# RMS-norm statistics in the tail of the kernel (PLE norm and final norm): how the squares are summed, handed to the column mean, and timed

A Trainium2 kernel in Tile, reviewed for correctness before it was run.

## The reference

~~~python
import functools
import jax, jax.numpy as jnp
from jax import lax
import numpy as np
D_MODEL = 1024
BATCH = 1
SEQ = 1024
DEPTH = 1
DEC_BATCH = 1
DEC_SEQ = 64
PAST_LEN = 1024
CHUNK = 64
N_HEADS = 16
HEAD_DIM = 64
D_ATT = N_HEADS * HEAD_DIM
D_CONV = D_MODEL
CONV_W = 31
N_PAST_CHUNKS = 8
ATT_PAST = N_PAST_CHUNKS * CHUNK
REL_CLIP = 128
D_FF = 2816
FFN_W = 3
PLE_DIM = 256
N_IN = 2 * D_CONV + 3 * D_ATT + 2 * D_MODEL
SPLITS = [D_CONV, 2 * D_CONV, 2 * D_CONV + D_ATT, 2 * D_CONV + 2 * D_ATT, 2 * D_CONV + 3 * D_ATT]
EPS = 1e-6
NEG_INF = -1e30
kernel_name = "streaming_conformer_hybrid_step"
def rms_norm(x, g):
    xf = x.astype(jnp.float32)
    y = xf * lax.rsqrt(jnp.mean(xf * xf, axis=-1, keepdims=True) + EPS)
    return (y * g.astype(jnp.float32)).astype(x.dtype)
def layer_norm(x, g, b):
    xf = x.astype(jnp.float32)
    mu = jnp.mean(xf, axis=-1, keepdims=True)
    var = jnp.mean(jnp.square(xf - mu), axis=-1, keepdims=True)
    y = (xf - mu) * lax.rsqrt(var + EPS)
    return (y * g.astype(jnp.float32) + b.astype(jnp.float32)).astype(x.dtype)
def causal_dwconv(x, hist, w, b):
    xe = jnp.concatenate([hist, x], axis=1)
    width, c = w.shape
    y = lax.conv_general_dilated(xe, w[:, None, :], window_strides=(1,), padding="VALID",
                                 dimension_numbers=("NWC", "WIO", "NWC"), feature_group_count=c)
    return y + b, xe[:, xe.shape[1] - (width - 1):]
def rel_bias(table, dist):
    return table[:, jnp.clip(dist, -REL_CLIP, REL_CLIP) + REL_CLIP].astype(jnp.float32)
def band_attention_prompt(q, k, v, rel_table):
    b, s, h, dh = q.shape
    nc = s // CHUNK
    n_band = N_PAST_CHUNKS + 1
    pad = ((0, 0), (ATT_PAST, 0), (0, 0), (0, 0))
    kc = jnp.pad(k, pad).reshape(b, nc + N_PAST_CHUNKS, CHUNK, h, dh)
    vc = jnp.pad(v, pad).reshape(b, nc + N_PAST_CHUNKS, CHUNK, h, dh)
    band_k = jnp.concatenate([kc[:, o:o + nc] for o in range(n_band)], axis=2)
    band_v = jnp.concatenate([vc[:, o:o + nc] for o in range(n_band)], axis=2)
    qc = q.reshape(b, nc, CHUNK, h, dh)
    sc = jnp.einsum("bnqhd,bnkhd->bnhqk", qc, band_k).astype(jnp.float32) * (dh ** -0.5)
    kj = jnp.arange(n_band * CHUNK)
    sc = sc + rel_bias(rel_table, jnp.arange(CHUNK)[:, None] + ATT_PAST - kj[None, :])[None, None]
    kpos = jnp.arange(nc)[:, None] * CHUNK - ATT_PAST + kj[None, :]
    sc = jnp.where((kpos >= 0)[None, :, None, None, :], sc, NEG_INF)
    pr = jax.nn.softmax(sc, axis=-1).astype(v.dtype)
    o = jnp.einsum("bnhqk,bnkhd->bnqhd", pr, band_v).reshape(b, s, h * dh)
    keep = min(ATT_PAST, s)
    return o, k[:, s - keep:], v[:, s - keep:]
def band_attention_sample(q, k, v, rel_table, cache_k, cache_v):
    b, t, h, dh = q.shape
    l = cache_k.shape[1]
    ks = jnp.concatenate([cache_k, k], axis=1)
    vs = jnp.concatenate([cache_v, v], axis=1)
    sc = jnp.einsum("bqhd,bkhd->bhqk", q, ks).astype(jnp.float32) * (dh ** -0.5)
    sc = sc + rel_bias(rel_table, jnp.arange(t)[:, None] + l - jnp.arange(l + t)[None, :])[None]
    pr = jax.nn.softmax(sc, axis=-1).astype(v.dtype)
    o = jnp.einsum("bhqk,bkhd->bqhd", pr, vs).reshape(b, t, h * dh)
    return o, ks[:, t:], vs[:, t:]
def trunk_layer(x, p, conv_hist, ffn_hist, attend, prm):
    (norm_mix, w_in, conv_dw, conv_dw_b, conv_ln_g, conv_ln_b, w_conv_out, rel_table, w_att_out,
     b_gate, w_out, norm_ffn, w_ffn_up, ffn_dw, ffn_dw_b, w_ffn_down, norm_ple, w_ple_gate, w_ple_proj) = prm
    b, t, _ = x.shape
    h = rms_norm(x, norm_mix)
    glu_a, glu_b, q, k, v, gates = jnp.split(h @ w_in, SPLITS, axis=-1)
    u = glu_a * jax.nn.sigmoid(glu_b)
    c, conv_state = causal_dwconv(u, conv_hist, conv_dw, conv_dw_b)
    c = jax.nn.silu(layer_norm(c, conv_ln_g, conv_ln_b)) @ w_conv_out
    shp = (b, t, N_HEADS, HEAD_DIM)
    a, k_state, v_state = attend(q.reshape(shp), k.reshape(shp), v.reshape(shp), rel_table)
    a = a @ w_att_out
    g = jax.nn.sigmoid(gates + b_gate)
    x = x + (g[..., :D_MODEL] * c + g[..., D_MODEL:] * a) @ w_out
    h = rms_norm(x, norm_ffn)
    up, gate = jnp.split(h @ w_ffn_up, 2, axis=-1)
    up, ffn_state = causal_dwconv(up, ffn_hist, ffn_dw, ffn_dw_b)
    x = x + (jax.nn.gelu(up, approximate=False) * gate) @ w_ffn_down
    h = rms_norm(x, norm_ple)
    x = x + jax.nn.sigmoid(h @ w_ple_gate) * (p @ w_ple_proj)
    return x, k_state, v_state, conv_state, ffn_state
def setup_inputs(seed: int = 0) -> dict:
    key = jax.random.key(seed)
    ks = iter(jax.random.split(key, 40))
    def nrm(shape, scale=1.0):
        return jax.random.normal(next(ks), shape, jnp.float32) * scale
    def gain(shape):
        return 1.0 + nrm(shape, 0.01)
    l_cache = min(ATT_PAST, PAST_LEN)
    return {
        "x_prompt": nrm((BATCH, SEQ, D_MODEL)),
        "x_sample": nrm((DEC_BATCH, DEC_SEQ, D_MODEL)),
        "p_prompt": nrm((DEPTH, BATCH, SEQ, PLE_DIM)),
        "p_sample": nrm((DEPTH, DEC_BATCH, DEC_SEQ, PLE_DIM)),
        "cache_att_k": nrm((DEPTH, DEC_BATCH, l_cache, N_HEADS, HEAD_DIM)),
        "cache_att_v": nrm((DEPTH, DEC_BATCH, l_cache, N_HEADS, HEAD_DIM)),
        "state_conv": nrm((DEPTH, DEC_BATCH, CONV_W - 1, D_CONV), 0.5),
        "state_ffn_conv": nrm((DEPTH, DEC_BATCH, FFN_W - 1, D_FF)),
        "norm_mix": gain((DEPTH, D_MODEL)),
        "w_in": nrm((DEPTH, D_MODEL, N_IN), D_MODEL ** -0.5),
        "conv_dw": nrm((DEPTH, CONV_W, D_CONV), CONV_W ** -0.5),
        "conv_dw_b": nrm((DEPTH, D_CONV), 0.01),
        "conv_ln_g": gain((DEPTH, D_CONV)),
        "conv_ln_b": nrm((DEPTH, D_CONV), 0.01),
        "w_conv_out": nrm((DEPTH, D_CONV, D_MODEL), D_CONV ** -0.5),
        "rel_table": nrm((DEPTH, N_HEADS, 2 * REL_CLIP + 1), 0.1),
        "w_att_out": nrm((DEPTH, D_ATT, D_MODEL), D_ATT ** -0.5),
        "b_gate": nrm((DEPTH, 2 * D_MODEL), 0.01),
        "w_out": nrm((DEPTH, D_MODEL, D_MODEL), D_MODEL ** -0.5),
        "norm_ffn": gain((DEPTH, D_MODEL)),
        "w_ffn_up": nrm((DEPTH, D_MODEL, 2 * D_FF), D_MODEL ** -0.5),
        "ffn_dw": nrm((DEPTH, FFN_W, D_FF), FFN_W ** -0.5),
        "ffn_dw_b": nrm((DEPTH, D_FF), 0.01),
        "w_ffn_down": nrm((DEPTH, D_FF, D_MODEL), D_FF ** -0.5),
        "norm_ple": gain((DEPTH, D_MODEL)),
        "w_ple_gate": nrm((DEPTH, D_MODEL, D_MODEL), D_MODEL ** -0.5),
        "w_ple_proj": nrm((DEPTH, PLE_DIM, D_MODEL), PLE_DIM ** -0.5),
        "norm_final": gain((D_MODEL,)),
    }
def reference(x_prompt, x_sample, p_prompt, p_sample, cache_att_k, cache_att_v, state_conv, state_ffn_conv,
              norm_mix, w_in, conv_dw, conv_dw_b, conv_ln_g, conv_ln_b, w_conv_out, rel_table, w_att_out,
              b_gate, w_out, norm_ffn, w_ffn_up, ffn_dw, ffn_dw_b, w_ffn_down, norm_ple, w_ple_gate,
              w_ple_proj, norm_final):
    xp, xs = x_prompt, x_sample
    bp = xp.shape[0]
    zero_conv = jnp.zeros((bp, CONV_W - 1, D_CONV), xp.dtype)
    zero_ffn = jnp.zeros((bp, FFN_W - 1, D_FF), xp.dtype)
    kp_l, vp_l, cp_l, fp_l, ks_l, vs_l, cs_l, fs_l = [], [], [], [], [], [], [], []
    for i in range(DEPTH):
        prm = (norm_mix[i], w_in[i], conv_dw[i], conv_dw_b[i], conv_ln_g[i], conv_ln_b[i], w_conv_out[i],
               rel_table[i], w_att_out[i], b_gate[i], w_out[i], norm_ffn[i], w_ffn_up[i], ffn_dw[i],
               ffn_dw_b[i], w_ffn_down[i], norm_ple[i], w_ple_gate[i], w_ple_proj[i])
        xp, kp, vp, cp, fp = trunk_layer(xp, p_prompt[i], zero_conv, zero_ffn, band_attention_prompt, prm)
        attend_s = functools.partial(band_attention_sample, cache_k=cache_att_k[i], cache_v=cache_att_v[i])
        xs, ksn, vsn, csn, fsn = trunk_layer(xs, p_sample[i], state_conv[i], state_ffn_conv[i], attend_s, prm)
        kp_l.append(kp); vp_l.append(vp); cp_l.append(cp); fp_l.append(fp)
        ks_l.append(ksn); vs_l.append(vsn); cs_l.append(csn); fs_l.append(fsn)
    y_prompt = rms_norm(xp, norm_final)
    y_sample = rms_norm(xs, norm_final)
    new_k_prompt = jnp.stack(kp_l)
    new_v_prompt = jnp.stack(vp_l)
    new_conv_prompt = jnp.stack(cp_l)
    new_ffn_prompt = jnp.stack(fp_l)
    new_k_sample = jnp.stack(ks_l)
    new_v_sample = jnp.stack(vs_l)
    new_conv_sample = jnp.stack(cs_l)
    new_ffn_sample = jnp.stack(fs_l)
    return (y_prompt, y_sample, new_k_prompt, new_v_prompt, new_conv_prompt, new_ffn_prompt,
            new_k_sample, new_v_sample, new_conv_sample, new_ffn_sample)
_first_inputs = setup_inputs
def setup_inputs(seed=0):
    import zlib
    import numpy as np
    out = dict(_first_inputs(seed))
    spreads = {}
    factors = {'norm_mix': 5.587,
     'conv_dw_b': 8.0,
     'conv_ln_g': 8.0,
     'conv_ln_b': 8.0,
     'rel_table': 8.0,
     'b_gate': 8.0,
     'norm_ffn': 5.523,
     'ffn_dw_b': 8.0,
     'norm_ple': 8.0,
     'norm_final': 6.222}
    for name, (base, spread) in spreads.items():
        noise = np.random.default_rng([zlib.crc32(name.encode()), seed]).standard_normal(out[name].shape)
        drawn = base * np.exp(spread * noise) if base else spread * noise
        out[name] = __import__('jax').numpy.asarray(drawn.astype(out[name].dtype))
    for name, factor in factors.items():
        out[name] = (out[name] * factor).astype(out[name].dtype)
    return out
_narrow_inputs = setup_inputs
def setup_inputs(seed=0):
    out = dict(_narrow_inputs(seed))
    wider = {'conv_ln_g': 6.5,
     'conv_ln_b': 6.02,
     'b_gate': 3.49,
     'norm_ffn': 4.6,
     'ffn_dw_b': 4.44,
     'norm_ple': 12.0,
     'w_ple_gate': 3.09,
     'norm_final': 7.03}
    for name, times in wider.items():
        mean = out[name].mean()
        out[name] = (mean + times * (out[name] - mean)).astype(out[name].dtype)
    return out
_drawn_inputs = setup_inputs
def setup_inputs(seed=0):
    import zlib
    import numpy as np
    out = dict(_drawn_inputs(seed))
    spreads = {}
    factors = {}
    for name, (base, spread) in spreads.items():
        noise = np.random.default_rng([zlib.crc32(name.encode()), seed]).standard_normal(out[name].shape)
        drawn = base * np.exp(spread * noise) if base else spread * noise
        out[name] = __import__('jax').numpy.asarray(drawn.astype(out[name].dtype))
    for name, factor in factors.items():
        out[name] = (out[name] * factor).astype(out[name].dtype)
    return out
~~~

## The kernel before

This version passed the check below.

Parts that the change does not touch are left out, as marked.

~~~python
from contextlib import ExitStack
import numpy as np
import concourse.bass as bass
import concourse.tile as tile
from concourse import mybir
from concourse._compat import with_exitstack
F32 = mybir.dt.float32
F32R = mybir.dt.float32r
AF = mybir.ActivationFunctionType
ALU = mybir.AluOpType
PSUM = bass.MemoryType.PSUM
DRAM = bass.MemoryType.DRAM
P = 128
D = 1024
KT = 8
SEQ = 1024
SMP = 64
T = SEQ + SMP
DFF = 2816
NF = DFF // P
NH = 16
PAST = 512
CW = 31
EPS = 1e-6
BIG = 1e30
GR = [(0, 384), (384, 384), (768, 320)]
CW_S = 2 * (CW - 1) + SEQ
UW = 1152
CCOL = SEQ + (CW - 1) + SMP
CGR = [(0, 384), (384, 384), (768, CCOL - 768)]
UPW = 2 + SEQ + 2 + SMP
PAIR = 2184
KW = SEQ + PAST + SMP
RATIO = 0.46
ROWS = (0, 1, 2, 3)
HT = T // 2
GQ = [(272 * i, 272) for i in range(4)]
LAG = (1, 1, 4)
HDVE = {0: (1, 2, 3, 4), 1: (0, 1, 2, 4, 6), 2: (0, 2, 4, 6)}
WARM = 14
SUMS = {0: [(0, (0, 2, 4, 6)), (0, (1, 3, 5, 7))], 1: [(1, (0, 1, 2, 3, 4)), (0, (5, 6, 7))],
        2: [(1, (0, 1, 2, 3, 6)), (0, (4, 5, 7))]}
SQ = {-1: [(1, 0), (1, 1), (1, 2)], 0: [(1, 3)], 1: [(1, 4)], 2: [(1, 5), (1, 6)], 3: [(1, 7)], 6: [(2, 0)],
      7: [(2, 1)], 8: [(2, 2)], 9: [(2, 3), (2, 4)], 10: [(2, 5)], 11: [(2, 6), (2, 7)]}
ADD = {0: [(1, 1)], 1: [(1, 2)], 2: [(1, 3), (1, 4)], 3: [(1, 6)], 5: [(1, 7)], 8: [(2, 1), (2, 2)],
       10: [(2, 3)], 11: [(2, 5), (2, 6)], 12: [(2, 7)]}
COL = {5: [(1, 0), (1, 1)], 13: [(2, 0), (2, 1)]}
TOT = COL
SPR = {6: 1, 14: 2}
EV = (2, 3)
W2 = (6, 6)
PCOLS = {}
_o = 0
for _n, _c in (("norm_mix", 8), ("conv_dw", 8 * CW), ("conv_dw_b", 8), ("conv_ln_g", 8), ("conv_ln_b", 8),
               ("b_gate", 16), ("norm_ffn", 8), ("ffn_dw", NF * 3), ("ffn_dw_b", NF), ("norm_ple", 8),
               ("norm_final", 8), ("state_conv", 8 * (CW - 1)), ("state_ffn", NF * 2)):
    PCOLS[_n] = _o
    _o += _c
NPAR = _o
@with_exitstack
def encoder_step(ctx: ExitStack, tc: tile.TileContext, I, O):
    nc = tc.nc
    dma_in = nc.sync.dma_start
    dma_st = nc.gpsimd.dma_start
    dma_act = nc.scalar.dma_start
    const = ctx.enter_context(tc.tile_pool(name="const", bufs=1))
    dram = ctx.enter_context(tc.tile_pool(name="dram", bufs=1, space=DRAM))
    wp = ctx.enter_context(tc.tile_pool(name="wp", bufs=2))
    xc = ctx.enter_context(tc.tile_pool(name="xc", bufs=8))
    ap_ = ctx.enter_context(tc.tile_pool(name="pa", bufs=8))
    ident = const.tile([P, P], F32, name="ident")
    cc = const.tile([P, NPAR + 4 * NF + 8], F32, name="cc")
    par = cc[:, 0:NPAR]
    fst = cc[:, NPAR:NPAR + 4 * NF].rearrange("p (i c) -> p i c", c=4)
    o = NPAR + 4 * NF
    ones, mhalf, sv, rv = cc[:, o:o + 1], cc[:, o + 1:o + 2], cc[:, o + 2:o + 5], cc[:, o + 5:o + 8]
    e_d = dram.tile([NH, 767], F32, name="e_d")
    f_d = [dram.tile([P, 767], F32, name="f_d") for _ in range(NH)]
    a_d = dram.tile([KT, P, 2, T], F32, name="a_d")
    s_d = dram.tile([16, P, T], F32, name="s_d")
# ... lines 81 to 88 left out
    def w_load():
# ... lines 90 to 93 left out
        t = wp.tile([P, KT, P], F32, tag="raw", name="raw", bufs=2)
# ... lines 95 to 98 left out
    def w_flush():
        while w_pend:
            w_pend.pop(0)()
    def w_split():
        i = ws["split"]
# ... lines 104 to 107 left out
        _, k, big = units[i]
        raw = raws.pop(i)
        if big:
            pool, tag = (ap_, "pair") if big == "a" else (bp_[0], "pb")
            hl = pool.tile([P, 2, KT, P], F32R, tag=tag, name="wbig")
        else:
            hl = wp.tile([P, 2, KT, P], F32R, tag="whl", name="whl", bufs=2)
# ... lines 115 to 123 left out
    def w_use():
# ... lines 125 to 128 left out
        ws["used"] += 1
        return hls.pop(i)
    def w_ahead(n=1):
        while ws["split"] < min(ws["used"] + n, len(units)):
# ... lines 133 to 135 left out
    def mm3(ps, hl, rhs, c0, n, K=KT, hook=None, wsel=None):
        wsel = wsel or (lambda hl, s, k: hl[:, s, k, :])
        for k in range(K):
            r = rhs[k]
            nc.tensor.matmul(ps, lhsT=wsel(hl, 0, k), rhs=r[:, 0, c0:c0 + n], start=(k == 0), stop=False)
            nc.tensor.matmul(ps, lhsT=wsel(hl, 0, k), rhs=r[:, 1, c0:c0 + n], start=False, stop=False)
            nc.tensor.matmul(ps, lhsT=wsel(hl, 1, k), rhs=r[:, 0, c0:c0 + n], start=False, stop=(k == K - 1))
            if type(hook) is dict:
                if k in hook:
                    hook[k]()
            elif hook is not None and k == K // 2 - 1:
                hook()
    def split_into(dst, c0, n, src, scale=1.0):
# ... lines 149 to 152 left out
    def norm_parts(srcs, gain, R, n, dst, c0, tmp, on_dve=()):
# ... lines 154 to 156 left out
                              in1=dst[f][:, 0, c0:c0 + n].bitcast(F32), op=ALU.subtract)
        for f in range(KT + 1):
            if f < KT:
                hn[f] = tmp()
                nc.vector.scalar_tensor_tensor(out=hn[f][:, 0:n], in0=srcs[f], scalar=pc(gain, f), in1=R[:, 0:n],
                                               op0=ALU.mult, op1=ALU.mult)
                nc.scalar.activation(out=dst[f][:, 0, c0:c0 + n], in_=hn[f][:, 0:n], func=AF.Copy)
                if f not in on_dve:
                    low(f, nc.gpsimd)
            if f >= 1 and f - 1 in on_dve:
                low(f - 1, nc.vector)
            yield
    def col_mean(acc_ap, n, name, add_eps, power):
        nt = (n + P - 1) // P
        ps = misc[0].tile([P, 512], F32, tag="m", name="st_ps")
        for t in range(nt):
            nc.tensor.matmul(ps[:, t:t + 1], lhsT=acc_ap[:, t * P:(t + 1) * P], rhs=ones, start=True, stop=True)
        nc.vector.tensor_scalar(out=sv[:, 0:nt], in0=ps[:, 0:nt], scalar1=EPS if add_eps else 0.0, scalar2=None,
                                op0=ALU.add)
        if power:
            nc.gpsimd.tensor_tensor(out=rv[:, 0:nt], in0=sv[:, 0:nt], in1=mhalf.to_broadcast([P, nt]), op=ALU.pow)
            return rv
        return sv
    def spread(col, n, ps=None):
        nt = (n + P - 1) // P
        if ps is None:
            ps = misc[0].tile([P, 512], F32, tag="m", name="sp_ps")
        for t in range(nt):
            nc.tensor.matmul(ps[:, t * P:(t + 1) * P], lhsT=col[:, t:t + 1].to_broadcast([P, P]), rhs=ident,
                             start=True, stop=True)
        return ps
    with tc.manual_schedule():
# ... lines 189 to 214 left out
        def late_units():
            for ch in chunks[:-1]:
                for f in range(8):
                    units.append((w_down[f][:, ch[0]:ch[-1] + 1, :], len(ch), False))
                    if ch is chunks[-2] and f in ROWS:
                        units.append((w_down[:, :, chunks[-1][ROWS.index(f)], :].rearrange("f p c -> p f c"), KT, "a"))
            for f in range(8):
                units.append((I["w_ple_gate"][f], KT, "a" if 2 <= f < 6 else False))
        hT = [ap_.tile([P, 2, T], F32R, tag="pair", name="hT") for _ in range(KT)]
        xt = [xc.tile([P, CCOL], F32, tag="xc", name="xt") for _ in range(KT)]
        for g, (c0, n) in enumerate(GR):
            for f in range(KT):
                dma_in(out=xt[f][:, c0:c0 + n], in_=I["x"][:, f, c0:c0 + n])
            if g == 0:
# ... lines 229 to 231 left out
                w_load()
        nc.vector.memset(ones, 1.0 / D)
        nc.vector.memset(mhalf, -0.5)
        att = ExitStack()
        at = att.enter_context(tc.tile_pool(name="att", bufs=1))
        pjp = att.enter_context(tc.tile_pool(name="pj", bufs=2, space=PSUM))
        ps_o = att.enter_context(tc.tile_pool(name="ps_o", bufs=1, space=PSUM))
        ps_m = att.enter_context(tc.tile_pool(name="ps_m", bufs=1, space=PSUM))
        misc[0] = ps_m
        head = ExitStack()
        ps_h = head.enter_context(tc.tile_pool(name="ps_h", bufs=1, space=PSUM))
        ps_st = [None]
        hsq2 = at.tile([P, 2, KW], F32, tag="K", name="hsq")
# ... lines 245 to 249 left out
        def head_small():
            rr = at.tile([NH, 257], F32, tag="sg", name="rr", bufs=2)
            dma_in(out=rr, in_=I["rel_rev"])
            et = at.tile([NH, 767], F32, tag="vst", name="et")
# ... lines 254 to 263 left out
        def bg_tick(budget, most):
            debt[0] = min(debt[0] + budget, 2.5)
            while bg and debt[0] > 0 and most > 0:
                cost, fn = bg.pop(0)
                fn()
                debt[0] -= cost
# ... lines 270 to 272 left out
        def conv_jobs(f):
            def tap0():
                c_t[f] = xc.tile([P, CCOL], F32, tag="xc", name="c")
# ... lines 276 to 278 left out
            def tap(j):
                def go():
# ... lines 281 to 283 left out
                    if j == CW - 1:
                        u_t.pop(f)
                return go
            bg.append((0.7, tap0))
# ... lines 288 to 294 left out
        def ln_add(f):
            def go():
                if f == 1:
                    st["acc"] = at.tile([P, UW], F32, tag="lnb", name="lacc")
# ... lines 299 to 302 left out
        def ln_jobs():
            NT = (CCOL + P - 1) // P
            def mean(power):
                def go():
                    ps = misc[0].tile([P, 512], F32, tag="m", name="st_ps")
                    for t in range(NT):
                        nc.tensor.matmul(ps[:, t:t + 1], lhsT=st["acc"][:, t * P:(t + 1) * P], rhs=ones, start=True,
                                         stop=True)
                    st["v"] = at.tile([P, 12], F32, tag="lv", name="lv", bufs=3)
                    nc.vector.tensor_scalar(out=st["v"][:, 0:NT], in0=ps[:, 0:NT], scalar1=EPS if power else 0.0,
                                            scalar2=None, op0=ALU.add)
                    if power:
                        r = at.tile([P, 12], F32, tag="lv", name="lr", bufs=3)
                        h = at.tile([P, 12], F32, tag="lv", name="lh", bufs=3)
                        nc.gpsimd.memset(h, -0.5)
                        nc.gpsimd.tensor_tensor(out=r[:, 0:NT], in0=st["v"][:, 0:NT], in1=h[:, 0:NT], op=ALU.pow)
                        st["v"] = r
                return go
            def spr(g):
                def go():
                    if g == 0:
                        st["B"] = at.tile([P, UW], F32, tag="lnb", name="lnb")
                    ps = misc[0].tile([P, 512], F32, tag="m", name="sp_ps")
                    for t in range(3):
                        nc.tensor.matmul(ps[:, t * P:(t + 1) * P],
                                         lhsT=st["v"][:, 3 * g + t:3 * g + t + 1].to_broadcast([P, P]), rhs=ident,
                                         start=True, stop=True)
                    nc.scalar.activation(out=st["B"][:, 384 * g:384 * g + 384], in_=ps[:, 0:384], func=AF.Copy)
                return go
# ... lines 332 to 334 left out
            def square(f):
                def go():
                    if f == 0:
                        st["acc"] = xc.tile([P, UW], F32, tag="u", name="lacc2", bufs=2)
                        nc.vector.memset(st["acc"][:, CCOL:UW], 0.0)
                        st["sq"] = xc.tile([P, UW], F32, tag="u", name="lsq", bufs=2)
                    out = st["acc"] if f == 0 else st["sq"]
                    nc.scalar.activation(out=out[:, 0:CCOL], in_=c_t[f], func=AF.Square)
                return go
            def add2(f):
                return lambda: nc.vector.tensor_tensor(out=st["acc"][:, 0:CCOL], in0=st["acc"][:, 0:CCOL],
                                                       in1=st["sq"][:, 0:CCOL], op=ALU.add)
            def scale(f):
                return lambda: nc.vector.tensor_tensor(out=c_t[f], in0=c_t[f], in1=st["B"][:, 0:CCOL], op=ALU.mult)
# ... lines 349 to 351 left out
            def tanh(f):
                def go():
                    th = st["sq"] if f % 2 else st["acc"]
                    nc.scalar.activation(out=th[:, 0:CCOL], in_=c_t[f], func=AF.Tanh)
                return go
            def silu(f):
                def go():
                    th = st["sq"] if f % 2 else st["acc"]
                    nc.vector.scalar_tensor_tensor(out=c_t[f], in0=th[:, 0:CCOL], scalar=1.0, in1=c_t[f],
                                                   op0=ALU.add, op1=ALU.mult)
# ... lines 362 to 377 left out
            wait(2.5)
            bg.append((2.5, mean(True)))
            wait(2.0)
            for g in range(3):
# ... lines 382 to 396 left out
        def step_S(st):
# ... lines 398 to 410 left out
            ps = ps_st[0].tile([P, 2, 2, 512], F32, tag="st", name="s_ps")
# ... lines 412 to 420 left out
            for h in range(2):
                s = at.tile([P, 640], F32, tag="s", name="s", bufs=4)
                sm = at.tile([P, 3], F32, tag="sm", name="sm", bufs=6)
# ... lines 424 to 434 left out
        def step_T(st):
            m, n = st["m"], st["n"]
            ps = ps_st[0].tile([P, 2, 1024], F32, tag="st", name="t_ps")
# ... lines 438 to 442 left out
            for h in range(2):
                pt = at.tile([P, 640], F32, tag="pt", name="pt", bufs=4)
# ... lines 445 to 456 left out
        def step_PV(sts):
            o_ps = ps_o.tile([P, 512], F32, tag="o", name="o_ps")
# ... lines 459 to 468 left out
            aT = at.tile([P, 2, 2 * P], F32R, tag="aT", name="aT")
# ... lines 470 to 526 left out
        def load_head(i):
            c = cur[i]
            c["bias"] = []
            for h in range(2):
                b = at.tile([P, 640], F32, tag=f"bias{h}", name="bias")
# ... lines 532 to 536 left out
        def kc_load(i):
            kc_t[i] = at.tile([P, 576], F32, tag="vst", name="kc")
# ... lines 539 to 556 left out
        def job_begin(kind, i):
            hl = w_use()
            if kind == "q":
                cur[i] = {"Q": at.tile([P, 2, T], F32R, tag="Q", name="Q")}
                kc_load(i)
                load_head(i)
            if kind == "k":
                if i < 7:
                    bias_rows(i + 1)
                cur[i]["K"] = at.tile([P, 2, KW], F32R, tag="K", name="K")
# ... lines 567 to 574 left out
        def job_group(kind, i, g, hl):
            c0, n = GR[g]
            ps_full = pjp.tile([P, 512], F32, tag="pj", name="pj")
# ... lines 578 to 580 left out
        def evac(kind, i, g, ps):
                c0, n = GR[g]
                if kind == "gb":
                    if g == 0:
                        while i - 2 in u_t:
                            bg.pop(0)[1]()
                        u = xc.tile([P, UW], F32, tag="u", name="u", bufs=2)
# ... lines 588 to 593 left out
                elif kind == "ga":
# ... lines 595 to 598 left out
                    if g == 2:
                        cst = at.tile([P, 2 * (CW - 1)], F32, tag="cst", name="cst")
# ... lines 601 to 605 left out
                elif kind == "s":
                    sg = at.tile([P, 384], F32, tag="sg", name="sg", bufs=2)
# ... lines 608 to 612 left out
                elif kind == "k":
# ... lines 614 to 617 left out
                    if g == 1:
                        c["kst"] = at.tile([P, 640], F32, tag="pt", name="kst", bufs=4)
# ... lines 620 to 626 left out
                elif kind == "v":
                    c = cur[i]
                    if g == 0:
                        c["v"] = at.tile([P, 13, P], F32, tag="v", name="v")
                        c["vst"] = at.tile([P, T], F32, tag="vst", name="vst")
                        dma_in(out=c["v"][:, 8:12, :], in_=I["v_cache"][i])
                    nc.scalar.activation(out=c["vst"][:, c0:c0 + n], in_=ps, func=AF.Copy)
                    def vt(c=c, c0=c0, n=n, g=g):
                        tp = ps_m.tile([P, 512], F32, tag="m", name="v_ps")
# ... lines 636 to 650 left out
        wz = at.tile([P, 512], mybir.dt.bfloat16, tag="sg", name="wz", bufs=2)
        nc.vector.memset(wz, 0.0)
        def warm(n):
            ps = ps_h.tile([P, 2, 512], F32, tag="w", name="warm")
            for _ in range(n):
                nc.tensor.matmul(ps[:, 0, :], lhsT=wz[:, 0:P], rhs=wz, start=True, stop=True)
        stat, tot = {}, {}
        def head_acc(g, f):
            c0, n = GR[g]
            eng, fs = next(x for x in SUMS[g] if f in x[1])
            sq = sq_of(g, f)
            if n < 384 and f == fs[0]:
                nc.gpsimd.memset(hsq[f % 2][:, f // 2 * 384 + n:f // 2 * 384 + 384], 0.0)
            nc.scalar.activation(out=sq, in_=xt[f][:, c0:c0 + n], func=AF.Square)
        def head_add(g, f):
            eng, fs = next(x for x in SUMS[g] if f in x[1])
            if f != fs[0]:
                sq = sq_of(g, f)
                a = sq_of(g, fs[0])
                (nc.gpsimd if eng else nc.vector).tensor_tensor(out=a, in0=a, in1=sq, op=ALU.add)
        def head_col(g, j):
            if g not in stat:
                stat[g] = ps_m.tile([P, 512], F32, tag="m", name="st_ps")
            f = SUMS[g][j][1][0]
            a = hsq[f % 2][:, f // 2 * 384:f // 2 * 384 + 384]
            for t in range(3):
                nc.tensor.matmul(stat[g][:, 3 * j + t:3 * j + t + 1], lhsT=a[:, t * P:(t + 1) * P], rhs=ones,
                                 start=True, stop=True)
        def head_tot(g, j):
            ps = stat[g][:, 3 * j:3 * j + 3]
# ... lines 681 to 686 left out
            if tot[g] == len(SUMS[g]):
                nc.gpsimd.tensor_tensor(out=rv, in0=sv, in1=mhalf.to_broadcast([P, 3]), op=ALU.pow)
                hd[g] = rv
        def head_spread(g):
            pool, tag = (ps_h, "r") if g == 1 else (ps_o, "o")
            hd[g] = spread(hd[g], GR[g][1], pool.tile([P, 512], F32, tag=tag, name="hr_ps"))
# ... lines 693 to 695 left out
        w2 = [wp.tile([P, 2, KT, P], F32R, tag="whl", name="whl", bufs=2) for _ in range(2)]
# ... lines 697 to 702 left out
        def begin(g):
            c0, n = GR[g]
            parts[g] = norm_parts([xt[f][:, c0:c0 + n] for f in range(KT)], "norm_mix", hd[g], n, hT, c0,
                                  lambda: at.tile([P, 640], F32, tag="s", name="hn", bufs=4), HDVE[g])
            two = ps_h.tile([P, 2, 512], F32, tag="w", name="pj") if g == 1 else None
            for x, kind in enumerate(("gb", "ga")):
                t = two[:, x, :] if g == 1 else pjp.tile([P, 512], F32, tag="pj", name="pj")
                acc[kind, g] = t[:, 0:n]
        def prod(kind, g, k):
            c0, n = GR[g]
            w, r, ps = w2[kind == "ga"], hT[k], acc[kind, g]
            nc.tensor.matmul(ps, lhsT=w[:, 0, k, :], rhs=r[:, 0, c0:c0 + n], start=(k == 0), stop=False)
            nc.tensor.matmul(ps, lhsT=w[:, 0, k, :], rhs=r[:, 1, c0:c0 + n], start=False, stop=False)
            nc.tensor.matmul(ps, lhsT=w[:, 1, k, :], rhs=r[:, 0, c0:c0 + n], start=False, stop=(k == KT - 1))
        def pre(sl):
            for g, f in SQ.get(sl, ()):
# ... lines 719 to 742 left out
        w_hi(1, 0, KT)
        w_lo(1, 0, 4, nc.gpsimd)
        w_lo(1, 4, KT, nc.gpsimd)
        warm(W2[0])
        head_spread(0)
# ... lines 748 to 750 left out
        for sl in range(3 * KT + 3 + LAG[2]):
# ... lines 752 to 769 left out
            if sl == 4:
                raws.pop(0), raws.pop(1)
            if sl == 3 * KT:
                w_ahead(1)
        head_small()
        xt = None
        head.close()
        w_defer[0] = True
        ps_st[0] = att.enter_context(tc.tile_pool(name="ps_st", bufs=1, space=PSUM))
        for kind, i in order_1a[2:-1]:
# ... lines 780 to 785 left out
        bp = ctx.enter_context(tc.tile_pool(name="pb", bufs=8, reuse_waits="tile"))
        pj = ctx.enter_context(tc.tile_pool(name="pj2", bufs=6, space=PSUM, reuse_waits="tile"))
        pm = ctx.enter_context(tc.tile_pool(name="pm2", bufs=2, space=PSUM, reuse_waits="tile"))
        misc[0] = pm
        bp_[0] = bp
        def pjt():
            return pj.tile([P, 512], F32, tag="pj", name="pj")
        cs = []
        def cs_split(f):
            t = bp.tile([P, 2, T], F32R, tag="pb", name="cs")
# ... lines 796 to 799 left out
        sgl = xc.tile([P, T], F32, tag="u", name="sgl", bufs=2)
# ... lines 801 to 812 left out
        def load_tg(i):
            if i < 16:
                tg_t[i] = xc.tile([P, T], F32, tag="u", name="tg", bufs=2)
# ... lines 816 to 819 left out
        def load_ap():
            t = ap_.tile([P, 2, T], F32R, tag="pair", name="aP")
# ... lines 822 to 824 left out
        for f in range(KT):
            hl = w_use()
            tg = tg_t.pop(f)
            t1.append(xc.tile([P, T], F32, tag="xc", name="t1"))
            for g, (c0, n) in enumerate(GR):
# ... lines 830 to 839 left out
        for f in range(KT):
            hl = w_use()
            tg = tg_t.pop(8 + f)
            mp = bp.tile([P, 2, T], F32R, tag="pb", name="mp")
            m_p.append(mp)
# ... lines 845 to 849 left out
                nc.vector.tensor_tensor(out=tv, in0=tv, in1=gv, op=ALU.add)
                split_into(mp, c0, n, tv, scale=0.5)
                if g == 0:
                    w_ahead(1)
            load_tg(8 + f + 2)
            x = xc.tile([P, T], F32, tag="xc", name="x")
            dma_st(out=x, in_=I["x"][:, f, :])
            xr.append(x)
        later = []
        clk = [0.0]
        accs = {}
        tmp_ = [None, 0]
        q_d = dram.tile([NF, P, T], F32, name="q_d")
        x_d = dram.tile([KT, P, T], F32, name="x_d")
        def new_acc(w):
            acc = xc.tile([P, UW], F32, tag="u", name="acc3", bufs=2)
            tmp_[0] = xc.tile([P, UW], F32, tag="u", name="tmp3", bufs=2)
            if w == 384:
                nc.vector.memset(acc[:, T:UW], 0.0)
            accs.clear()
            accs.update({g: acc[:, w * g:w * g + w] for g in range((T + w - 1) // w)})
        def tmp384():
            tmp_[1] = (tmp_[1] + 1) % 3
            return tmp_[0][:, 384 * tmp_[1]:384 * tmp_[1] + 384]
        def run_later(force=False):
            while later and (force or later[0][0] <= clk[0]):
                later.pop(0)[1]()
        def mmg(ps, hl, rhs, c0, n, K=KT, **kw):
            mm3(ps, hl, rhs, c0, n, K=K, **kw)
            clk[0] += 3 * K * (150 if n > 300 else 126)
            run_later()
        def resid(f, c0, n, ps, first, g):
            xv = xr[f][:, c0:c0 + n]
            nc.vector.tensor_tensor(out=xv, in0=xv, in1=ps, op=ALU.add)
            sumsq(f, c0, n, first, g)
        def sumsq(f, c0, n, first, g):
            xv = xr[f][:, c0:c0 + n]
            if first:
                nc.scalar.activation(out=accs[g][:, 0:n], in_=xv, func=AF.Square)
            else:
                sq = tmp384()
                nc.scalar.activation(out=sq[:, 0:n], in_=xv, func=AF.Square)
                nc.vector.tensor_tensor(out=accs[g][:, 0:n], in0=accs[g][:, 0:n], in1=sq[:, 0:n], op=ALU.add)
        def norm_to(g, gain, dst, d1=4500, d2=4000, step=0):
            c0, n = GR[g]
            st = {}
            def s1():
                st["rv"] = col_mean(accs[g], n, "n", True, True)
            def s2():
                R = spread(st["rv"], n)
                st["it"] = norm_parts([xr[f][:, c0:c0 + n] for f in range(KT)], gain, R, n, dst, c0, tmp384)
            later.append((clk[0] + d1, s1))
            later.append((clk[0] + d1 + d2, s2))
            for f in range(KT + 1):
                later.append((clk[0] + d1 + d2 + f * step, lambda: next(st["it"])))
            later.append((clk[0] + d1 + d2 + KT * step, lambda: normed.add((gain, g))))
        normed = set()
        def need(gain, g):
            while (gain, g) not in normed:
                later.pop(0)[1]()
        xb = {}
        def part(nm, kt, s, c, n):
            if nm in ("B11", "B12", "T1"):
                t, b = m_p[kt], HT * (nm != "B11")
            elif nm in ("B21", "B22"):
                t, b = m_p[4 + kt], HT * (nm == "B22")
            else:
# ... lines 917 to 927 left out
        def scaled(f, c0, n, R):
            xv = xr[f][:, c0:c0 + n]
            nc.vector.scalar_tensor_tensor(out=xv, in0=xv, scalar=pc("norm_ffn", f), in1=R[:, 0:n], op0=ALU.mult,
                                           op1=ALU.mult)
        def q_stats(g):
            n = GQ[g][1]
            ps = misc[0].tile([P, 512], F32, tag="m", name="st_ps")
            nt = n // P
            r = n - nt * P
            for t in range(nt):
                nc.tensor.matmul(ps[:, t:t + 1], lhsT=accs[g][:, t * P:(t + 1) * P], rhs=ones, start=True, stop=True)
            nc.tensor.matmul(ps[0:r, nt:nt + 1], lhsT=accs[g][:, nt * P:n], rhs=ones, start=True, stop=True)
            for a, w in ((P, slice(0, nt)), (r, slice(nt, nt + 1))):
                nc.vector.tensor_scalar(out=sv[0:a, w], in0=ps[0:a, w], scalar1=EPS, scalar2=None, op0=ALU.add)
            for a, w in ((P, slice(0, nt)), (r, slice(nt, nt + 1))):
                nc.gpsimd.tensor_tensor(out=rv[0:a, w], in0=sv[0:a, w],
                                        in1=mhalf[0:a].to_broadcast([a, w.stop - w.start]), op=ALU.pow)
        def q_spread(g):
            n = GQ[g][1]
            ps = misc[0].tile([P, 512], F32, tag="m", name="sp_ps")
            for t in range((n + P - 1) // P):
                w = min(P, n - t * P)
                nc.tensor.matmul(ps[:, t * P:t * P + w], lhsT=rv[0:w, t:t + 1].to_broadcast([w, P]),
                                 rhs=ident[0:w, 0:w], start=True, stop=True)
            return ps
        def q_steps(g, R):
# ... lines 954 to 972 left out
        def up_load(i, which=(0, 1)):
            for x in which:
                if x and i:
                    t = xc.tile([P, KT, P], F32, tag="u", name="raw", bufs=2)
                else:
                    t = wp.tile([P, KT, P], F32, tag="raw", name="raw", bufs=2)
# ... lines 979 to 983 left out
        HOME = {"S1": "A21", "S2": "A11", "S3": "A22", "S4": "A12"}
# ... lines 985 to 995 left out
        def w_two():
            t = wp.tile([P, 4, 4, P], F32R, tag="whl", name="wq2", bufs=2)
            return t[:, 0:2], t[:, 2:4]
        def w_one():
            return xc.tile([P, 2, 4, P], F32R, tag="xc", name="wq1")
        def prod(ps, i, nm, b, j, start, stop):
            q = wq[i, nm]
            for kt in range(4):
                h, l = part(b, kt, 0, 272 * j, 272), part(b, kt, 1, 272 * j, 272)
                nc.tensor.matmul(ps, lhsT=q[:, 0, kt, :], rhs=h, start=start and kt == 0, stop=False)
                nc.tensor.matmul(ps, lhsT=q[:, 0, kt, :], rhs=l, start=False, stop=False)
                nc.tensor.matmul(ps, lhsT=q[:, 1, kt, :], rhs=h, start=False, stop=stop and kt == 3)
        def both(pss, i, nm, b, start=True, stop=True):
            for j in range(2):
                prod(pss[j], i, nm, b, j, start, stop)
# ... lines 1011 to 1024 left out
        for g, (c0, n) in enumerate(GQ):
# ... lines 1026 to 1042 left out
            if g == 1:
                for s in range(2):
                    xb["T2", s] = ap_.tile([P, 2, T], F32R, tag="pair", name="bq")
        run_later(force=True)
        dma_st(out=O["k_keep"], in_=I["k_old"])
        dma_st(out=O["v_keep"], in_=I["v_old"])
        W = UPW - 2
        px = [None, None]
        px[0] = ap_.tile([P, PAIR], F32, tag="pair", name="ug")
        x4 = ap_.tile([P, 2, T], F32R, tag="pair", name="bq")
        px[1] = ap_.tile([P, PAIR], F32, tag="pair", name="ug")
        for s in range(2):
            xb["T3", s] = ap_.tile([P, 2, T], F32R, tag="pair", name="bq")
        x5 = ap_.tile([P, 2, T], F32R, tag="pair", name="bq")
# ... lines 1057 to 1064 left out
        def pieces(j, *where):
            return (208, 64) if j == 1 and "u1" in where else (272,)
        def put(i, where, pss):
            for j in range(2):
# ... lines 1069 to 1078 left out
        def u_begin(i):
            ut = px[i % 2]
            nc.gpsimd.memset(ut[:, 0:2], 0.0)
            o = PCOLS["state_ffn"] + 2 * i
            nc.gpsimd.tensor_copy(ut[:, 2 + SEQ:4 + SEQ], par[:, o:o + 2])
        def conv_a(i):
            ut = px[i % 2]
            nc.gpsimd.tensor_copy(fst[:, i, 0:2], ut[:, SEQ:SEQ + 2])
            nc.gpsimd.tensor_copy(fst[:, i, 2:4], ut[:, UPW - 2:UPW])
            if i < 2:
                ct[i] = xc.tile([P, UW], F32, tag="u", name="ct", bufs=2)
            else:
                ct[i] = xc.tile([P, CCOL], F32, tag="xc", name="ct")
# ... lines 1092 to 1098 left out
        def conv_b(i):
            t = ct.pop(i)
            ut = px[i % 2]
            for o, w, a in ((0, SEQ, 0), (SEQ, SMP, SEQ + 2)):
# ... lines 1103 to 1141 left out
        SRC = {"T1": (0, 1), "T2": (4, 1), "T3": (0, 0), "T4": (4, 0)}
# ... lines 1143 to 1178 left out
        def g_load(i, pool, tag):
            t = pool.tile([P, 2, T], F32R, tag=tag, name="gp")
# ... lines 1181 to 1200 left out
        for i in range(2, NF):
# ... lines 1202 to 1217 left out
            A = both(banks(), i, "S1", "T1")
# ... lines 1219 to 1246 left out
        for f in range(KT):
            xr.append(xc.tile([P, T], F32, tag="xc", name="x"))
            dma_st(out=xr[f], in_=x_d[f])
        pP, wpp, h3, rows = [], [], [], []
        def ple_prep():
            praw = bp.tile([P, 2, T], F32, tag="pb", name="praw")
            dma_st(out=praw, in_=I["p"])
            wraw = bp.tile([P, KT, 2, P], F32, tag="pb", name="wraw")
            dma_st(out=wraw, in_=I["w_ple_proj"])
            yield
            for k in range(2):
                t = bp.tile([P, 2, T], F32R, tag="pb", name="pP")
# ... lines 1259 to 1261 left out
            wpp.extend(bp.tile([P, KT, 2, P], F32R, tag="pb", name="wpp") for _ in range(2))
# ... lines 1263 to 1265 left out
        def down(ps, hl, gs, g, ks, K):
            c0, n = GR[g]
            for k in ks:
                h, l = gs[k][:, 0, c0:c0 + n], gs[k][:, 1, c0:c0 + n]
                nc.tensor.matmul(ps, lhsT=hl[:, 0, k, :], rhs=h, start=k == 0, stop=False)
                nc.tensor.matmul(ps, lhsT=hl[:, 0, k, :], rhs=l, start=False, stop=False)
                nc.tensor.matmul(ps, lhsT=hl[:, 1, k, :], rhs=h, start=False, stop=k == K - 1)
        def x_add(f, g, ps):
            c0, n = GR[g]
            xv = xr[f][:, c0:c0 + n]
            nc.vector.tensor_tensor(out=xv, in0=xv, in1=ps, op=ALU.add)
        fetch = {0: (0, 1, 2, 3, 4, 5), 1: (0, 1, 2, 3, 4), 2: (3, 3, 4, 4)}
        ple_it = ple_prep()
        for ci, ch in enumerate(chunks[:-1]):
            gs = [gs_of[i] for i in ch]
            K = len(ch)
# ... lines 1282 to 1302 left out
            for f in range(f0, KT):
                hl = w_use()
                for g, (c0, n) in enumerate(GR):
# ... lines 1306 to 1308 left out
                    if g == 0:
                        w_ahead(1 if ci < 2 else 2)
                    if g == 1 and f in nxt:
                        pool, tag = (bp, "pb") if ci == 1 else (ap_, "pair")
                        for i in nxt[f]:
                            g_load(i, pool, tag)
                for i in nxt.get(f - 1, ()):
                    g_split(i)
                if ci == 0 and f == 2:
                    g_split(nxt[0][0])
                if ci == 2:
# ... lines 1320 to 1324 left out
        gs = [gs_of[i] for i in chunks[-1]]
        nk = len(gs)
        h3.extend(gs)
        for g, (c0, n) in enumerate(GR):
            for f in range(KT):
                ps = pjt()
                mmg(ps[:, 0:n], rows, gs, c0, n, K=nk, wsel=lambda r, s, k, f=f: r[k][:, s, f, :])
                resid(f, c0, n, ps[:, 0:n], f == 0, g)
                if g == 0 and f in (0, 3):
                    next(ple_it)
                if g == 0 and f == 5:
                    h3.extend([bp.tile([P, 2, T], F32R, tag="pb", name="h3") for _ in range(KT - nk)])
            norm_to(g, "norm_ple", h3, 3600 if g < 1 else 4500, 1800, 1500 if g < 2 else 1200)
            if g == 0:
                w_ahead(1)
        def fin(g):
            c0, n = GR[g]
            st = {}
            def s1():
                st["rv"] = col_mean(accs[g], n, "n", True, True)
            def s2():
                R = spread(st["rv"], n)
                for f in range(KT):
                    xv = xr[f][:, c0:c0 + n]
                    nc.vector.scalar_tensor_tensor(out=xv, in0=xv, scalar=pc("norm_final", f), in1=R[:, 0:n],
                                                   op0=ALU.mult, op1=ALU.mult)
                    dma_in(out=O["y"][:, f, c0:c0 + n], in_=xv)
            later.append((clk[0] + 4500, s1))
            later.append((clk[0] + 8500, s2))
        def ple(f, g, hl):
            c0, n = GR[g]
            need("norm_ple", g)
            ps = pjt()
            mmg(ps[:, 0:n], hl, h3, c0, n)
            p2 = pjt()
            mmg(p2[:, 0:n], None, pP, c0, n, K=2, wsel=lambda _, s, k, f=f: wpp[s][:, f, k, :])
            z = tmp384()
            nc.scalar.activation(out=z[:, 0:n], in_=ps[:, 0:n], func=AF.Tanh, scale=0.5)
            nc.vector.scalar_tensor_tensor(out=z[:, 0:n], in0=z[:, 0:n], scalar=1.0, in1=p2[:, 0:n], op0=ALU.add,
                                           op1=ALU.mult)
            xv = xr[f][:, c0:c0 + n]
            nc.vector.scalar_tensor_tensor(out=xv, in0=z[:, 0:n], scalar=0.5, in1=xv, op0=ALU.mult, op1=ALU.add)
            sumsq(f, c0, n, f == 0, g)
        whl = [w_use() for _ in range(2)]
# ... lines 1369 to 1373 left out
        for g in range(3):
            for f in range(2, KT):
                ple(f, g, whl[f - 2])
            fin(g)
        run_later(force=True)
_OUTS = {
    "y": (P, KT, T), "k_new": (KT, P, 576), "v_new": (KT, P, 576), "k_keep": (448, D), "v_keep": (448, D),
    "conv_new": (P, KT, 60), "ffn_new": (P, NF, 4),
}
def kernel(**inputs):
# ... lines 1384 to 1398 left out
    par = np.concatenate([
        pv(a["norm_mix"][0]), fm(a["conv_dw"][0]).reshape(P, -1), pv(a["conv_dw_b"][0]), pv(a["conv_ln_g"][0]),
        pv(a["conv_ln_b"][0]), pv(a["b_gate"][0]), pv(a["norm_ffn"][0]), fm(a["ffn_dw"][0]).reshape(P, -1),
        pv(a["ffn_dw_b"][0]), pv(a["norm_ple"][0]), pv(a["norm_final"]), fm(a["state_conv"][0, 0]).reshape(P, -1),
        fm(a["state_ffn_conv"][0, 0]).reshape(P, -1)], axis=1)
    ins = {
# ... lines 1405 to 1416 left out
    I = {k[3:]: nc.dram_tensor(k, v.shape, mybir.dt.from_np(v.dtype), kind="ExternalInput").ap()
         for k, v in ins.items()}
    O = {k: nc.dram_tensor(f"out_{k}", s, F32, kind="ExternalOutput").ap() for k, s in _OUTS.items()}
# ... lines 1420 to 1438 left out
~~~

## The change

The last feature tile's squares no longer go through a Vector add into the accumulator. They stay in a rotating temporary, and the TensorE column-mean matmul sums accumulator and temporary together in PSUM. This takes one Vector add per group off the path to the PLE and final norms. The delays of the deferred PLE-norm steps are retuned to match.

~~~diff
--- before.py
+++ after.py
@@ -165,13 +165,15 @@
                     low(f, nc.gpsimd)
             if f >= 1 and f - 1 in on_dve:
                 low(f - 1, nc.vector)
             yield
-    def col_mean(acc_ap, n, name, add_eps, power):
+    def col_mean(acc_ap, n, name, add_eps, power, rest):
         nt = (n + P - 1) // P
         ps = misc[0].tile([P, 512], F32, tag="m", name="st_ps")
         for t in range(nt):
-            nc.tensor.matmul(ps[:, t:t + 1], lhsT=acc_ap[:, t * P:(t + 1) * P], rhs=ones, start=True, stop=True)
+            for a in (acc_ap, rest):
+                nc.tensor.matmul(ps[:, t:t + 1], lhsT=a[:, t * P:(t + 1) * P], rhs=ones, start=(a is acc_ap),
+                                 stop=(a is rest))
         nc.vector.tensor_scalar(out=sv[:, 0:nt], in0=ps[:, 0:nt], scalar1=EPS if add_eps else 0.0, scalar2=None,
                                 op0=ALU.add)
         if power:
             nc.gpsimd.tensor_tensor(out=rv[:, 0:nt], in0=sv[:, 0:nt], in1=mhalf.to_broadcast([P, nt]), op=ALU.pow)
@@ -858,8 +860,9 @@
         later = []
         clk = [0.0]
         accs = {}
         tmp_ = [None, 0]
+        rest = {}
         q_d = dram.tile([NF, P, T], F32, name="q_d")
         x_d = dram.tile([KT, P, T], F32, name="x_d")
         def new_acc(w):
             acc = xc.tile([P, UW], F32, tag="u", name="acc3", bufs=2)
@@ -885,17 +888,22 @@
         def sumsq(f, c0, n, first, g):
             xv = xr[f][:, c0:c0 + n]
             if first:
                 nc.scalar.activation(out=accs[g][:, 0:n], in_=xv, func=AF.Square)
+            elif n > 300 and f == KT - 1:
+                sq = rest[g] = tmp384()
+                if n < 384:
+                    nc.gpsimd.memset(sq[:, n:384], 0.0)
+                nc.scalar.activation(out=sq[:, 0:n], in_=xv, func=AF.Square)
             else:
                 sq = tmp384()
                 nc.scalar.activation(out=sq[:, 0:n], in_=xv, func=AF.Square)
                 nc.vector.tensor_tensor(out=accs[g][:, 0:n], in0=accs[g][:, 0:n], in1=sq[:, 0:n], op=ALU.add)
         def norm_to(g, gain, dst, d1=4500, d2=4000, step=0):
             c0, n = GR[g]
             st = {}
             def s1():
-                st["rv"] = col_mean(accs[g], n, "n", True, True)
+                st["rv"] = col_mean(accs[g], n, "n", True, True, rest.pop(g))
             def s2():
                 R = spread(st["rv"], n)
                 st["it"] = norm_parts([xr[f][:, c0:c0 + n] for f in range(KT)], gain, R, n, dst, c0, tmp384)
             later.append((clk[0] + d1, s1))
@@ -1333,16 +1341,16 @@
                 if g == 0 and f in (0, 3):
                     next(ple_it)
                 if g == 0 and f == 5:
                     h3.extend([bp.tile([P, 2, T], F32R, tag="pb", name="h3") for _ in range(KT - nk)])
-            norm_to(g, "norm_ple", h3, 3600 if g < 1 else 4500, 1800, 1500 if g < 2 else 1200)
+            norm_to(g, "norm_ple", h3, 4400 if g < 1 else 5800, 2800, 1500 if g < 2 else 1200)
             if g == 0:
                 w_ahead(1)
         def fin(g):
             c0, n = GR[g]
             st = {}
             def s1():
-                st["rv"] = col_mean(accs[g], n, "n", True, True)
+                st["rv"] = col_mean(accs[g], n, "n", True, True, rest.pop(g))
             def s2():
                 R = spread(st["rv"], n)
                 for f in range(KT):
                     xv = xr[f][:, c0:c0 + n]
~~~

## The check

The check is the build for the chip, then a run in the instruction-level simulator with its race detector on. The run must end, and the outputs must be finite and agree with the reference within bounds. The ways it can end:

A. it passes
B. a data race: two accesses to the same memory (SBUF, PSUM or DRAM) that nothing orders, a PSUM bank conflict among them
C. a semaphore race: a wait that different increments can meet, or an increment or clear that is not ordered with a wait and can change what the wait sees
D. deadlock or hang: instructions wait on each other for ever, whether the build finds the cycle, the simulator stops, or the run times out
E. NaN or inf turns up in an output or on the way
F. wrong values: finite, but they differ from the reference by more than the check allows
G. a read of memory that was never written or still holds another tile's data, or an access out of bounds
H. the build refuses the kernel: no space, an operand or instruction that the hardware rules do not allow, or a check of the builder such as low-precision accumulation
I. the chip stops the program with an error

## The review, before the run

**Least trusted place: how long `rest[g]` lives.** `sq = rest[g] = tmp384()` is one of three 384-column slices of one tile, handed out round-robin. It must survive until `s1` emits `col_mean(..., rest.pop(g))`. Program order decides which value is read, so dependency tracking cannot save a slice that is handed out again first. The third `tmp384()` call after it reuses the slice. Callers are `sumsq`, `ple` (`z`) and `norm_parts`, which `norm_to` passes `tmp384` for `hn[f]`.

**Clock.** The last chunk has four tiles, matching the four `ROWS` units. All groups have n > 300, so each `mmg` adds 3·4·150 = 1800. `run_later()` runs inside `mmg`, before `resid`. Take clock 0 at the end of g=0.

- g=0: `s1` is due at 4400, `s2` and step 0 at 7200, then one step per 1500; step 7 falls at 17700. `s1` runs in the f=2 `mmg` of g=1, after one `tmp384` call (f=1). Safe.
- g=1: its f=7 ends at 14400, and `s1` is due at 20200. Steps 5, 6 and 7 of g=0 are still queued ahead. At 16200 steps 5 and 6 take two slices; at 18000 step 7 takes the third, which is `rest[1]`. `s1` runs at 21600 and sums `hn[7]` of group 0 instead of `xr[7]²`. The mean square loses about an eighth, but accs[1] dominates and it stays positive: finite but wrong.
- g=2: its f=7 ends at 28800, and `s1` is due at 34600. Steps 4 to 7 of g=1 are queued at 29000, 30500, 32000 and 33500. The first `ple` product has K=8 and moves the clock to 32400, so steps 4, 5 and 6 run. Step 6 overwrites `rest[2]` with `hn[6]` of group 1. Whatever the omitted lines do, the queue keeps these steps ahead of `s1`.

**Consequence for the padding.** Group 2 has n=320. `nc.gpsimd.memset(sq[:, n:384], 0.0)` zeroes columns 320..383, but step 6 writes `hn` with n=384, so those columns now hold signed normalized activations. `accs[2]` is zero there. Rows 64..127 of mean column 2 become (sum of 128 `hn` values)/1024 + 1e-6. With gain near 8 that is about ±0.09, negative for about half the rows. `op=ALU.pow` with −0.5 then yields NaN.

`spread` multiplies all 128 rows of that column by `ident`, and NaN·0 is NaN, so the whole 128-column block of R is poisoned. Columns 256..319 of group 2 are tokens 1024..1087, the entire sample sequence. NaN flows through `h3`, the PLE gate and `xr` into `y_sample`.

**Final norm.** After `fin(0)`, `s1` is due at +4500. The next `ple` adds 3600 and then 900, so it fires in the second `mmg`, before `z` takes a slice. The same holds for `fin(1)`, and `fin(2)` is forced at once. No reuse here.

**PSUM accumulation.** Each column runs start on `acc_ap` then stop on `rest`, and is closed before the next column starts. By the has_written rules on the Trainium skill's PSUM page, a later start in the bank clears bits but not finished data. Safe.

**Other callers.** The quarter-width groups (n=272) fail `n > 300` and keep the old add. `q_stats` does not use `rest`. Every visible `col_mean` call passes the new argument.

**Keys.** `rest[2]` of the PLE norm is popped before any f=7 `ple`, so the final norm does not collide with it.

**Races and deadlock.** The slices belong to one tracked tile and no new slot is allocated. Reuse waits on earlier readers and writers, so the fault is one of order in the program and not a hardware race.

**Unwritten reads.** Every column of the overwritten slices has been written.

Chances: A 4%, B 2%, C 1%, D 1%, E 77%, F 13%, G 1%, H 1%, I 0%.

Forecast: E.

## The result

The version produced NaN or inf.

~~~text
NonfiniteError: cc_70 has 3584 nan elements, 21.875%
~~~

## The repair

A later version passed the same check. Against the failing version:

~~~diff
--- before.py
+++ after.py
@@ -160,25 +160,26 @@
                 hn[f] = tmp()
                 nc.vector.scalar_tensor_tensor(out=hn[f][:, 0:n], in0=srcs[f], scalar=pc(gain, f), in1=R[:, 0:n],
                                                op0=ALU.mult, op1=ALU.mult)
                 nc.scalar.activation(out=dst[f][:, 0, c0:c0 + n], in_=hn[f][:, 0:n], func=AF.Copy)
                 if f not in on_dve:
                     low(f, nc.gpsimd)
             if f >= 1 and f - 1 in on_dve:
                 low(f - 1, nc.vector)
             yield
-    def col_mean(acc_ap, n, name, add_eps, power, rest):
+    def col_mean(acc_ap, n, name, add_eps, power, rest=None):
         nt = (n + P - 1) // P
         ps = misc[0].tile([P, 512], F32, tag="m", name="st_ps")
         for t in range(nt):
-            for a in (acc_ap, rest):
-                nc.tensor.matmul(ps[:, t:t + 1], lhsT=a[:, t * P:(t + 1) * P], rhs=ones, start=(a is acc_ap),
-                                 stop=(a is rest))
+            nc.tensor.matmul(ps[:, t:t + 1], lhsT=acc_ap[:, t * P:(t + 1) * P], rhs=ones, start=True,
+                             stop=(rest is None))
+            if rest is not None:
+                nc.tensor.matmul(ps[:, t:t + 1], lhsT=rest[:, t * P:(t + 1) * P], rhs=ones, start=False, stop=True)
         nc.vector.tensor_scalar(out=sv[:, 0:nt], in0=ps[:, 0:nt], scalar1=EPS if add_eps else 0.0, scalar2=None,
                                 op0=ALU.add)
         if power:
             nc.gpsimd.tensor_tensor(out=rv[:, 0:nt], in0=sv[:, 0:nt], in1=mhalf.to_broadcast([P, nt]), op=ALU.pow)
             return rv
         return sv
     def spread(col, n, ps=None):
         nt = (n + P - 1) // P
         if ps is None:
@@ -879,36 +880,36 @@
                 later.pop(0)[1]()
         def mmg(ps, hl, rhs, c0, n, K=KT, **kw):
             mm3(ps, hl, rhs, c0, n, K=K, **kw)
             clk[0] += 3 * K * (150 if n > 300 else 126)
             run_later()
         def resid(f, c0, n, ps, first, g):
             xv = xr[f][:, c0:c0 + n]
             nc.vector.tensor_tensor(out=xv, in0=xv, in1=ps, op=ALU.add)
             sumsq(f, c0, n, first, g)
-        def sumsq(f, c0, n, first, g):
+        def sumsq(f, c0, n, first, g, alone=False):
             xv = xr[f][:, c0:c0 + n]
             if first:
                 nc.scalar.activation(out=accs[g][:, 0:n], in_=xv, func=AF.Square)
-            elif n > 300 and f == KT - 1:
-                sq = rest[g] = tmp384()
-                if n < 384:
+            else:
+                sq = tmp384()
+                if alone:
                     nc.gpsimd.memset(sq[:, n:384], 0.0)
                 nc.scalar.activation(out=sq[:, 0:n], in_=xv, func=AF.Square)
-            else:
-                sq = tmp384()
-                nc.scalar.activation(out=sq[:, 0:n], in_=xv, func=AF.Square)
+                if alone:
+                    rest[g] = sq
+                    return
                 nc.vector.tensor_tensor(out=accs[g][:, 0:n], in0=accs[g][:, 0:n], in1=sq[:, 0:n], op=ALU.add)
         def norm_to(g, gain, dst, d1=4500, d2=4000, step=0):
             c0, n = GR[g]
             st = {}
             def s1():
-                st["rv"] = col_mean(accs[g], n, "n", True, True, rest.pop(g))
+                st["rv"] = col_mean(accs[g], n, "n", True, True)
             def s2():
                 R = spread(st["rv"], n)
                 st["it"] = norm_parts([xr[f][:, c0:c0 + n] for f in range(KT)], gain, R, n, dst, c0, tmp384)
             later.append((clk[0] + d1, s1))
             later.append((clk[0] + d1 + d2, s2))
             for f in range(KT + 1):
                 later.append((clk[0] + d1 + d2 + f * step, lambda: next(st["it"])))
             later.append((clk[0] + d1 + d2 + KT * step, lambda: normed.add((gain, g))))
         normed = set()
@@ -1343,19 +1344,19 @@
                 if g == 0 and f == 5:
                     h3.extend([bp.tile([P, 2, T], F32R, tag="pb", name="h3") for _ in range(KT - nk)])
             norm_to(g, "norm_ple", h3, 4400 if g < 1 else 5800, 2800, 1500 if g < 2 else 1200)
             if g == 0:
                 w_ahead(1)
         def fin(g):
             c0, n = GR[g]
             st = {}
             def s1():
-                st["rv"] = col_mean(accs[g], n, "n", True, True, rest.pop(g))
+                st["rv"] = col_mean(accs[g], n, "n", True, True, rest.get(g))
             def s2():
                 R = spread(st["rv"], n)
                 for f in range(KT):
                     xv = xr[f][:, c0:c0 + n]
                     nc.vector.scalar_tensor_tensor(out=xv, in0=xv, scalar=pc("norm_final", f), in1=R[:, 0:n],
                                                    op0=ALU.mult, op1=ALU.mult)
                     dma_in(out=O["y"][:, f, c0:c0 + n], in_=xv)
             later.append((clk[0] + 4500, s1))
             later.append((clk[0] + 8500, s2))
@@ -1366,19 +1367,19 @@
             mmg(ps[:, 0:n], hl, h3, c0, n)
             p2 = pjt()
             mmg(p2[:, 0:n], None, pP, c0, n, K=2, wsel=lambda _, s, k, f=f: wpp[s][:, f, k, :])
             z = tmp384()
             nc.scalar.activation(out=z[:, 0:n], in_=ps[:, 0:n], func=AF.Tanh, scale=0.5)
             nc.vector.scalar_tensor_tensor(out=z[:, 0:n], in0=z[:, 0:n], scalar=1.0, in1=p2[:, 0:n], op0=ALU.add,
                                            op1=ALU.mult)
             xv = xr[f][:, c0:c0 + n]
             nc.vector.scalar_tensor_tensor(out=xv, in0=z[:, 0:n], scalar=0.5, in1=xv, op0=ALU.mult, op1=ALU.add)
-            sumsq(f, c0, n, f == 0, g)
+            sumsq(f, c0, n, f == 0, g, f == KT - 1 and g == 2)
         whl = [w_use() for _ in range(2)]
         for j, (f, g) in enumerate(((0, 0), (0, 1), (1, 0), (1, 1), (0, 2), (1, 2))):
             ple(f, g, whl[f])
             if j >= 2:
                 w_ahead(j - 1)
         whl = [w_use() for _ in range(6)]
         for g in range(3):
             for f in range(2, KT):
                 ple(f, g, whl[f - 2])
~~~

## Which parts matter

Each of these was run through the same check:

- only the part of the repair at lines 169 to 169 (from `def col_mean(acc_ap, n, name, add_eps, power, rest):`) of the failing version: produced NaN or inf, as before
- only the part of the repair at lines 173 to 175 (from `for a in (acc_ap, rest):`) of the failing version: produced NaN or inf, as before
- only the part of the repair at lines 888 to 888 (from `def sumsq(f, c0, n, first, g):`) of the failing version: produced NaN or inf, as before
- the repair without its part at lines 892 to 899 (from `elif n > 300 and f == KT - 1:`) of the failing version: passed the check

## Why

**The fault.** The change parks a square in a slice that is handed out again before anyone reads it. `sq = rest[g] = tmp384()` takes one of three 384-column slices of one tile, in rotation. The reader is `col_mean(accs[g], n, "n", True, True, rest.pop(g))` inside `s1`, which sits in the `later` queue. Ahead of it sit steps of the previous group's `norm_parts`, and each of the first eight takes a slice through `tmp384`.

**Order of events.** Set the clock to 0 at the end of the first group of the last chunk. Each product there adds 3·4·150 = 1800.

- Group 1 finishes f=7 at 14400, and its `s1` is due at 20200. Its steps are due at 23000 + 1500·f.
- Group 2 finishes f=7 at 28800, and parks `rest[2]` with columns 320..383 zeroed. Group 1's steps 4 to 7 are still queued, due at 29000, 30500, 32000 and 33500.
- The first product of `ple(0, 0)` adds 3600, so the clock is 32400 and steps 4, 5 and 6 run. Step 6 makes the third `tmp384` call after the parking. It writes `hn[6]` of group 1 over all 384 columns of that slice.
- `ple(0, 1)` first calls `need("norm_ple", 1)`, which drains group 1's remaining steps. Its first product then passes 34600 and `s1` of group 2 runs on the overwritten slice.

**The arithmetic.** `accs[2]` is zero in columns 320..383. Rows 64..127 of mean column 2 are therefore the sum of 128 signed `hn` values over 1024, plus 1e-6. A negative row under `op=ALU.pow` with -0.5 gives NaN in the simulator. Elsewhere seven tiles of squares are added as well, so the sum stays positive; group 1's own overwritten slice makes it wrong but finite.

**The message.** 3584 elements at 21.875% means 16384 elements, a 128 × 128 operand, with 28 × 128 NaN. That fits `lhsT=col[:, t:t + 1].to_broadcast([P, P])` in `spread`, where `rv` is a slice of `cc`. It means 28 NaN rows, out of the 64 rows that can go negative.

**The repair.** The line that removes the fault is the call in `norm_to`, now `col_mean(accs[g], n, "n", True, True)`. The PLE norm no longer reads a parked slice. That call needs the default `rest=None` and the conditional second matmul in `col_mean`. Those two parts, each run alone, still gave NaN or inf, as did the new `sumsq` signature alone. `norm_to`'s call was not run alone.

The rewritten body of `sumsq` adds f=7's squares back into `accs[g]`. It parks a slice only when `alone` is set, for f=7 of group 2 in `ple`. The forced `run_later` that follows reads that slice before any other `tmp384` call. The full repair is a cure.

The run of the repair without that body passed, but by the code it only silences the check. There f=7's squares are still parked and the PLE norm never reads them. If the tiles carry equal energy, the mean is short by an eighth and R is about 7% high. The final norm, which still reads `rest.get(g)` in every group there, is right. So the reads in `fin` were not the cause.

`rest.get` in place of `rest.pop` has no part in the fault. The delays set by the failing change stay in the repair.

**Not settled.** No run shows that the operand belonged to group 2; the padding argument and the count of 28 point there. Whether earlier delays alone would have avoided the overwrite was not run.

## On a chip

Yes: the overwrite is in the program's own order of instructions, so a chip would also sum normalised activations as squares, and the PLE norm would be wrong in groups 1 and 2. This rests on the code; what the chip returns for a negative base under `ALU.pow` is shown nowhere.

## The review in hindsight

The review named the cause and the right letter. The deciding step was to count `tmp384()` calls on the queue's clock: "Step 6 overwrites `rest[2]` with `hn[6]` of group 1". It then asked what the zeroed padding held afterwards, which separated a mean that is merely wrong from one that goes negative. Its guess of "negative for about half the rows" of 64..127 meets 28 rows in the message.

One detail was not tested by the run. The review followed the NaN through R and `h3` into `y_sample`. The tool reported it earlier, in an operand shaped like the broadcast of `rv` that `spread` reads, so that later path was not shown. The verdict does not depend on it.

## What to carry to other kernels

When a change makes a value in a rotating scratch slice live longer, count every later call to the allocator up to the read, including calls made by deferred work queued ahead of the reader. Tracked dependencies only keep the program's order; they do not help when that order overwrites the value before its read. Check also what zeroed padding holds at the time of the read, since one signed overwrite there can turn a mean of squares negative. A pass does not prove the statistic right: a run above passed although, by its code, one norm left out one of eight tiles of squares.
